# A change to a kernel

A Trainium2 kernel in raw Bass. Each change is traced through the code before it is run; then its result is given, and at the end why.

## The inputs

From the reference program:

~~~python
D_MODEL = 1024
BATCH = 1
SEQ = 1024
DEPTH = 1
GRID_W = 64
D_MIX = D_MODEL
D_CONV = D_MIX // 2
D_ATTN = D_MIX - D_CONV
HEAD_DIM = 64
N_HEADS = D_ATTN // HEAD_DIM
CONV_WIDTH = 31
NA_ROWS = 8
NA_COLS = 16
D_FF = -(-8 * D_MODEL // (3 * 256)) * 256
D_IN = 2 * D_CONV + 3 * D_ATTN
EPS = 1e-6
CHUNK = 64
POOL_WIDTH = D_MODEL // 2
POOL_WINDOWS = (2, 4, 8, 16)
N_POOL_GROUPS = len(POOL_WINDOWS)
POOL_GROUP = POOL_WIDTH // N_POOL_GROUPS
SB_WIDTH = D_MODEL - POOL_WIDTH
SB_HEAD_DIM = 64
SB_HEADS = SB_WIDTH // SB_HEAD_DIM
Q_BLOCK = 128
D_FF_2 = 4 * D_MODEL
PLE_DIM = 256
IN_WIDTH = POOL_WIDTH + 3 * SB_WIDTH
_drawn_inputs = setup_inputs
def setup_inputs(seed=0):
    out = dict(first_inputs(seed))
    for name, value in second_inputs(seed + 1).items():
        if name != "x":
            out[name + "_2"] = value
    return out
def setup_inputs(seed=0):
    import zlib
    import numpy as np
    out = dict(_drawn_inputs(seed))
    spreads = {}
    factors = {'norm1_g': 4.86,
     'q_norm_g': 8.0,
     'k_norm_g': 8.0,
     'rpb': 5.461,
     'dw_bias': 10.656,
     'conv_ln_g': 18.336,
     'conv_ln_b': 17.838,
     'norm2_g': 3.87,
     'pool_scale_2': 21.576,
     'g_ple_2': 19.654,
     'g_mix_pre_2': 8.0,
     'g_sb_2': 8.0,
     'g_mix_post_2': 8.0,
     'g_mlp_pre_2': 8.0,
     'g_mlp_post_2': 8.0}
    for name, (base, spread) in spreads.items():
        noise = np.random.default_rng([zlib.crc32(name.encode()), seed]).standard_normal(out[name].shape)
        drawn = base * np.exp(spread * noise) if base else spread * noise
        out[name] = __import__('jax').numpy.asarray(drawn.astype(out[name].dtype))
    for name, factor in factors.items():
        out[name] = (out[name] * factor).astype(out[name].dtype)
    return out
~~~

## The kernel

This version passes the check below. Parts that the changes do not touch are left out, as marked.

~~~python
import concourse.bass as bass
from concourse import mybir
from contextlib import ExitStack
T = 1024
D = 1024
P = 128
KD = D // P
H2 = T // 2
EPS = 1e-6
GRID_W, ROWS, NA_ROWS, NA_COLS = 64, 16, 8, 16
HEADS, DH = 8, 64
TAPS = 31
PADT = TAPS // 2
FF1, FF2 = 2816, 4096
G = 4
NG1, TAIL = FF1 // P // G, FF1 // P % G
NG2 = FF2 // P // G
MASKED = -1.0e30
WINDOWS = (2, 4, 8, 16)
U_GLU = 0
U_QKV = U_GLU + 8
U_OUT = U_QKV + 12
U_FF = U_OUT + 8
U_TAIL = U_FF + NG1 * 3 * G
U_POOL = U_TAIL + 2 * TAIL + 4
U_QKV2 = U_POOL + 4
U_OUT2 = U_QKV2 + 12
U_MLP = U_OUT2 + 8
U_PLEP = U_MLP + NG2 * 2 * G
U_PLEG = U_PLEP + 4
U_END = U_PLEG + 8
class Chain:
    def __init__(self, eng, sem):
        self.eng, self.sem, self.base, self.local, self.i, self.per = eng, sem, 0, 0, None, 0
    def __call__(self, ins):
        ins.then_inc(self.sem, 1)
        self.local += 1
        return self.local
    def wait(self, mark=None):
        mark = self.local if mark is None else mark
        value = self.base + mark
        self.eng.wait_ge(self.sem, value if self.i is None else self.i * self.per + value)
    def enter(self, i, per):
        self.base, self.local, self.i, self.per = self.base + self.local, 0, i, per
    def leave(self, turns):
        assert self.local == self.per, (self.local, self.per)
        self.base, self.local, self.i = self.base + turns * self.per, 0, None
def key_rows(rp):
    first = [min(max(r - NA_ROWS // 2, 0), ROWS - NA_ROWS) for r in (2 * rp, 2 * rp + 1)]
    return first[0], first[1] + NA_ROWS - first[0]
def sb_tiles():
    out = []
    for h in range(2):
        for half in range(2):
            for b in range(4 * half + 3, -1, -1):
                lo = max(0, b * P - half * H2)
                out.append((h, half, b, lo, H2 - lo))
    return out
def runs_to(tiles, n):
    return sum(b != 4 * half + 3 for _, half, b, _, _ in tiles[:n + 1])
GAINS = (("norm1", 8), ("norm2", 8), ("g_mix_pre", 8), ("g_mix_post", 8), ("g_mlp_pre", 8),
         ("g_mlp_post", 8), ("g_ple", 8), ("q_g", 1), ("k_g", 1), ("dw_bias", 4), ("ln_g", 4),
         ("ln_b", 4), ("pool_scale", 4), ("g_sb", 4))
def up32(n):
    return -(-n // 32) * 32
def gains_at():
    at, out = 0, {}
    for name, n in GAINS:
        out[name] = at
        at += n
    return out
def program(nc, x, w_glu, w_qkv, w_out, w_ff, w_ffd, w_tail, w_taild, gains, taps, rpb,
            p_t, w_in2, w_pool, w_out2, w_mlp, w_mlpd, w_plep, w_pleg, out):
    f32, f32r = mybir.dt.float32, mybir.dt.float32r
    ALU, ACT = mybir.AluOpType, mybir.ActivationFunctionType
    ctx = ExitStack()
    with ctx:
        base = 16512
        def at(name, shape, offset, dt=f32):
            return nc.alloc_sbuf_tensor_at(name, shape, dt, offset=base + offset)
        def sem(name):
            return ctx.enter_context(nc.semaphore(name))
        KB32 = 4 * KD * T
        X = at("residual", [P, KD, T], 0)
        INH = at("input_hi", [P, KD, T], KB32, f32r)
        INL = at("input_lo", [P, KD, T], 2 * KB32, f32r)
# ... lines 87 to 89 left out
        RAW = at("weight_raw", [P, 2, 1024], W0)
        WH = at("weight_hi", [P, 2, 1024], W0 + 8192, f32r)
        WL = at("weight_lo", [P, 2, 1024], W0 + 16384, f32r)
        S0 = W0 + 24576
        RS = at("token_scale", [P, T], S0)
        SQ = at("squares", [P, T], S0 + 4096)
        TA = at("work_a", [P, T], S0 + 8192)
        TB = at("work_b", [P, T], S0 + 12288)
        TC = at("work_c", [P, T], S0 + 16384)
        C0 = S0 + 20480
        IDENT = at("identity", [P, P], C0)
        MEAN = at("mean_all", [P, P], C0 + 512)
        MEANH = at("mean_head", [P, P], C0 + 1024)
        NGAIN = gains.shape[1]
        GN = at("gains_sb", [P, NGAIN], C0 + 1536)
        TP = at("taps_sb", [P, 4, TAPS], C0 + 1536 + up32(4 * NGAIN))
        C1 = C0 + 1536 + up32(4 * NGAIN) + up32(16 * TAPS)
        EPSC = at("eps_col", [P, 2], C1)
        ZERO = at("zero_col", [P, 1], C1 + 64)
        GS = at("qk_gain", [P, 2], C1 + 32)
        UP = at("glu_padded", [P, 4, T + 2 * PADT], 0)
        UW = 4 * (T + 2 * PADT)
        U4 = up32(4 * UW)
        BT = [at(f"bias_table{i}", [P, 16, GRID_W], U4 + 4096 * i) for i in range(2)]
        BI = at("bias_inner", [P, 9, GRID_W], U4 + 8192)
        SB = [at(f"scores{i}", [P, 9 * GRID_W], U4 + 8192 + 2304 * (i + 1)) for i in range(2)]
        ST = at("softmax_stats", [P, 3, 16], U4 + 8192 + 3 * 2304)
        OC = [at(f"attn_out{c}", [P, T], up32(c * UW)) for c in range(4)]
        QH, QL, KH, KL = (at(n, [P, T], QK0 + 4096 * i, f32r)
                          for i, n in enumerate(("q_hi", "q_lo", "k_hi", "k_lo")))
        V = at("v_tokens", [P, 8, P], QK0 + 16384)
        PT = [at(f"probs_t{i}", [P, 5, P], QK0 + 20480 + 2560 * i) for i in range(2)]
        Y = at("conv_out", [P, 4, T], R2)
        NEG = at("masked_tile", [P, T], R2 + 16384)
        LT = [at(f"ln_work{c}", [P, T], R2 + 16384 + 4096 * c) for c in range(4)]
        HH = at("hidden_hi", [P, G, T], R2, f32r)
        HL = at("hidden_lo", [P, G, T], R2 + 16384, f32r)
        UB = at("pool_u", [P, 4, T], R2)
        OB = [at(f"sb_out{c}", [P, T], QK0 + 16384 + 4096 * c) for c in range(4)]
        V2 = at("v2_tokens", [P, 8, P], R2 + 16384)
        NTRI = at("minus_tri", [P, P], R2 + 20480)
        NONE = at("minus_ones", [P, P], R2 + 20992)
        NMASK = at("diag_masked", [P, P], R2 + 21504)
        KEEP = at("diag_keep", [P, P], R2 + 22016)
        WP = at("w_pool_sb", [P, 4, P], R2 + 22528)
        EX = [at(f"sb_e{i}", [P, H2], R2 + 24576 + 2048 * i) for i in range(2)]
        SPH = [at(f"sb_softplus_hi{i}", [P, H2], R2 + 28672 + 2048 * i, f32r) for i in range(2)]
        SPL = [at(f"sb_softplus_lo{i}", [P, H2], S0 + 12288 + 2048 * i, f32r) for i in range(2)]
        NTRIR = at("minus_tri_r", [P, P], C1 + 96, f32r)
        RUN = [at(f"sb_running{i}", [P, H2], o) for i, o in enumerate((S0 + 4096, R2 + 22528))]
        AW = [at("sb_weights0", [P, H2], S0 + 6144), TA[:, 0:H2]]
        MM = at("branch_out", [P, KD, T], QK0)
        PPH = at("ple_in_hi", [P, 2, T], 2 * KB32, f32r)
        PPL = at("ple_in_lo", [P, 2, T], 2 * KB32 + 8192, f32r)
        GL = at("gate_lo", [P, KD, T], QK0, f32r)
        EMB = at("embedding", [P, KD, T], KB32)
        GT = at("gate_out", [P, KD, T], R2)
        PPF = at("ple_in", [P, 2, T], 2 * KB32 + 16384)
        PS = ctx.enter_context(nc.psum_tensor("ps", [P, 8, H2], f32))
        def bank(b, n=2):
            return PS[:, b:b + n, :].rearrange("p b t -> p (b t)")
# ... lines 151 to 166 left out
        RUNS = runs_to(sb_tiles(), len(sb_tiles()))
        def g(name, k=0):
            return GN[:, g_of[name] + k:g_of[name] + k + 1]
        BD = nc.dram_tensor("bias_tables", [HEADS, P, 16 * GRID_W], f32).ap()
        N_TABLE_DMAS = 2 * (HEADS + NA_COLS - 1)
        @block.sync
        def _(sp):
            def load_unit(u, slot, src, width=1024):
                if not isinstance(u, int) or u >= 2:
                    sp.wait_ge(s["w_split"], u - 1)
                sp.dma_start(RAW[:, slot, 0:width], src).then_inc(s[f"w_loaded{slot}"], 16)
            def load_units(u0, w, n, width=1024):
                with sp.Fori(0, n // 2) as i:
                    for slot in range(2):
                        load_unit(i * 2 + u0 + slot, slot, w[bass.ds(i * 2 + slot, 1), :, :]
                                  .rearrange("u p n -> (u p) n"), width)
# ... lines 183 to 202 left out
            for j in range(2):
                load_unit(U_OUT + j, j % 2, w_out[j])
            sp.wait_ge(s["mix_lo"], 8)
            for k in range(4):
                sp.dma_start(X[:, 2 * k:2 * k + 2, :], x[:, 2 * k:2 * k + 2, :]).then_inc(s[f"x_in{k}"], 16)
# ... lines 208 to 244 left out
        def _(pool):
# ... lines 246 to 259 left out
            chain.wait()
            pool_.memset(EPSC[:, 1:2], EPS).then_inc(s["consts_ready"], 1)
            def split(u, slot, turn, width=1024):
                pool.wait_ge(s[f"w_loaded{slot}"], turn)
                if not isinstance(u, int) or u >= 2:
                    pool.wait_ge(s["unit_done"], u - 1)
                raw = RAW[:, slot, 0:width]
                pool_.tensor_tensor(WH[:, slot, 0:width], raw, ZERO[:].to_broadcast([P, width]), ALU.add).then_inc(s["w_hi"], 1)
                pool.wait_ge(s["w_hi"], u + 1)
                pool_.tensor_tensor(WL[:, slot, 0:width], raw, WH[:, slot, 0:width].bitcast(f32),
                                    ALU.subtract).then_inc(s["w_split"], 1)
            def splits(u0, n, width=1024):
                with pool.Fori(0, n // 2) as i:
                    for slot in range(2):
                        split(i * 2 + (u0 + slot), slot, i * 16 + 8 * u0 + 16, width)
# ... lines 275 to 291 left out
            chain.wait()
            pool_.tensor_tensor(NTRIR[:], NTRI[:], ZERO[:].to_broadcast([P, P]), ALU.add).then_inc(s["sb_const"], 1)
            splits(U_POOL + 2, U_QKV2 - U_POOL - 2)
            tiles = sb_tiles()
            for c in range(4):
# ... lines 297 to 299 left out
                for n, (h, half, b, l0, w) in enumerate(tiles):
                    if b == 4 * half + 3:
                        continue
                    N = c * len(tiles) + n
# ... lines 304 to 314 left out
                    pool_.tensor_tensor(run[:, pl:], ZERO[:].to_broadcast([P, H2 - pl]) if top else run0[:, pl:],
                                        before, ALU.add).then_inc(s["sb_run"], 1)
            splits(U_OUT2 + 2, U_MLP - U_OUT2)
            pool.wait_ge(s["scale_ready"], 4)
# ... lines 319 to 323 left out
            def add_square(k):
                pool.wait_ge(s["sq_ready"], 6 * KD + k + 1)
                pool.wait_ge(s["sq_added"], 6 * KD + k)
                pool_.tensor_tensor(SQ[:], (TA, TB)[k % 2][:], SQ[:] if k else ZERO[:].to_broadcast([P, T]),
                                    ALU.add).then_inc(s["sq_added"], 1)
            pool.wait_ge(s["mean_done"], 2 * 6)
            for k in range(KD - 2):
# ... lines 331 to 336 left out
        Q_BESIDE = (0, 1, 4, 12, 13, 16, 23)
        @block.tensor
        def _(pe):
            mm = nc.tensor.matmul
            def unit(u, slot, b, kc=8, nc_=1, inh=INH, inl=INL, k_ready=None):
                pe.wait_ge(s["w_split"], u + 1)
                for k in range(kc):
                    if k_ready:
                        k_ready(k)
                    last = chunk(slot, b, k, kc, nc_, inh, inl)
                last.then_inc(s["unit_done"], 1)
            def chunk(slot, b, k, kc=8, nc_=1, inh=INH, inl=INL):
                n = P * nc_
                for step, (w, a) in enumerate(((WH, inh), (WH, inl), (WL, inh))):
                    for c in range(nc_):
                        for h in range(2):
                            last = mm(PS[:, b + 2 * c + h, :],
                                      w[:, slot, k * n + P * c:k * n + P * (c + 1)],
                                      a[:, k, h * H2:(h + 1) * H2],
                                      start=(k == 0 and step == 0),
                                      stop=(k == kc - 1 and step == 2))
                return last
            def first_two(u, k_ready, inh=INH, inl=INL):
                order = [(j, k) for k in range(6) for j in range(2)] + [(0, 6), (0, 7), (1, 6), (1, 7)]
                for j, k in order:
                    if k == 0:
                        pe.wait_ge(s["w_split"], u + j + 1)
                    if j == 0:
                        k_ready(k)
                    last = chunk(j, 2 * j, k, inh=inh, inl=inl)
                    if k == KD - 1:
                        last.then_inc(s["unit_done"], 1)
            def mean(mat, src, b, signal):
                for h in range(2):
                    mm(PS[:, b + h, :], mat[:], src[:, h * H2:(h + 1) * H2], start=True, stop=True)\
                        .then_inc(s[signal], 1)
            def inputs(hi0, lo0):
                def ready(k):
                    pe.wait_ge(s["split_hi"], hi0 + k + 1)
                    pe.wait_ge(s["split_lo"], lo0 + k + 1)
                return ready
# ... lines 378 to 398 left out
                def head_sum(j):
                    def at_chunk(k):
                        if k == 3 - 2 * j:
                            pe.wait_ge(s["qk_sq"], 2 * c + j + 1)
                            if c == 3 and j:
                                pe.wait_ge(s["ln_cent"], 4)
                            if c and j:
                                pe.wait_ge(s["attn_out_done"], c)
                            elif c:
                                pe.wait_ge(s["pt_sb"], 16 * c)
                            mean(MEANH, (SQ, TC)[j], 4 + 2 * j, "norm_sum")
                    return at_chunk
# ... lines 411 to 431 left out
                def turn(n):
                    _, nk = key_rows(n % 8)
                    pe.wait_ge(s["probs_scaled"], 16 * c + n + 1)
                    if n:
                        pe.wait_ge(s["pt_sb"], 16 * c + n)
                    else:
                        pe.wait_ge(s["v_ready"], c + 1)
                    for b in range(5 if nk == 9 else 4):
                        w = P if b < 4 else GRID_W
                        last = nc.tensor.transpose(PS[0:w, 4 + b // 4, (b % 4) * P:(b % 4 + 1) * P],
                                                   SB[n % 2][:, b * P:b * P + w], IDENT[:])
                    last.then_inc(s["pt_done"], 1)
                def values(n):
                    h, rp = n // 8, n % 8
                    ks, nk = key_rows(rp)
                    pe.wait_ge(s["pt_sb"], 16 * c + n + 1)
                    nb = 5 if nk == 9 else 4
                    for b in range(nb):
                        w = P if b < 4 else GRID_W
                        last = mm(PS[DH * h:DH * (h + 1), 6 + rp // 4, (rp % 4) * P:(rp % 4 + 1) * P],
                                  V[0:w, ks // 2 + b, DH * h:DH * (h + 1)], PT[n % 2][0:w, b, :],
                                  start=(b == 0), stop=(b == nb - 1), skip_group_check=True)
                    last.then_inc(s["pv_done"], 1)
# ... lines 455 to 472 left out
            for j in range(8):
# ... lines 474 to 482 left out
                else:
                    pe.wait_ge(s["aux_free"], 1)
                def mix_ready(k):
                    pe.wait_ge(s["mix_hi"], k + 1)
                    pe.wait_ge(s["mix_lo"], k + 1)
                unit(u, j % 2, 2 * (j % 4), k_ready=mix_ready if j == 0 else None)
            def scale_sum(squares):
                pe.wait_ge(s["sq_added"], squares)
                mean(MEAN, SQ, 6, "mean_done")
            def scale_left(n):
                pe.wait_ge(s["scale_ready"], n)
            def ff_group(i, u0, n_h, up, split0, first=False, ready=None, scale=0):
                for j in range(2 if first else 0, up * n_h):
                    u = i * (up * G + G) + (u0 + j)
# ... lines 497 to 515 left out
                    def hidden(k):
                        pe.wait_ge(s["ff_hi"], i * n_h + (split0 + k + 1))
                        pe.wait_ge(s["ff_lo"], i * n_h + (split0 + k + 1))
# ... lines 519 to 533 left out
            def pool_product(j):
                pe.wait_ge(s["pool_d"], j + 1)
                b = 4 + 2 * (j % 2)
                for h in range(2):
                    last = mm(PS[:, b + h, :], WP[:, j, :], UB[:, j, h * H2:(h + 1) * H2], start=True, stop=True)
                last.then_inc(s["pool_y"], 1)
            pe.wait_ge(s["sb_const"], 1)
            tile = 0
            for c in range(4):
# ... lines 543 to 551 left out
                def beside_k(k):
                    if k == 2 and c:
                        pe.wait_ge(s["sb_osq"], c)
                        mean(MEANH, TA, 0, "sb_osum")
                    elif k == 3 and c == 0:
                        for m in (2, 3):
                            pe.wait_ge(s["pool_done"], m - 1)
                            pool_product(m)
# ... lines 560 to 569 left out
                def v_by_tokens():
                    pe.wait_ge(s["bank_free"], u + 3)
                    if c:
                        pe.wait_ge(s["sb_osq"], c)
                    for b in range(8):
                        last = nc.tensor.transpose(PS[:, 6 + b // 4, (b % 4) * P:(b % 4 + 1) * P],
                                                   TC[:, b * P:(b + 1) * P], IDENT[:])
                    last.then_inc(s["v2_tr"], 1)
                def next_q(k):
                    if k == 0:
                        pe.wait_ge(s["w_split"], u + 4)
                    last = chunk((u + 3) % 2, 4, k)
                    if k == KD - 1:
                        last.then_inc(s["unit_done"], 1)
                tiles = sb_tiles()
                def z_tile(n):
                    h, half, b, lo, w = tiles[n]
                    r = DH * h
                    if n >= 4:
                        pe.wait_ge(s["sb_exp"], c * len(tiles) + n - 3)
                    for q, k_, step in ((QH, KH, 0), (QL, KH, 1), (QH, KL, 2)):
                        last = mm(PS[:, n % 4, lo:], k_[r:r + DH, b * P:(b + 1) * P],
                                  q[r:r + DH, half * H2 + lo:(half + 1) * H2],
                                  start=(step == 0), stop=(step == 2), skip_group_check=True)
                    last.then_inc(s["sb_z"], 1)
# ... lines 595 to 610 left out
                def pv_tile(n):
                    h, half, b, lo, w = tiles[n]
                    pe.wait_ge(s["sb_exp"], c * len(tiles) + n + 1)
                    if n == 0:
                        pe.wait_ge(s["v2_ready"], c + 1)
                    mm(PS[DH * h:DH * (h + 1), 6 + half, lo:], V2[:, b, DH * h:DH * (h + 1)],
                       AW[n % 2][:, lo:], start=(b == 4 * half + 3), stop=(b == 0),
                       skip_group_check=True).then_inc(s["sb_pv"], 1)
# ... lines 619 to 621 left out
                for n in range(len(tiles)):
                    if n + 2 < len(tiles):
                        z_tile(n + 2)
                    if c < 3 and n in Q_BESIDE:
                        next_q(Q_BESIDE.index(n))
                    cum_tile(n)
# ... lines 628 to 633 left out
            def mix_ready(k):
                if k == 2:
                    pe.wait_ge(s["sb_osq"], 4)
                    mean(MEANH, TA, 4, "sb_osum")
                pe.wait_ge(s["mix_hi"], 8 + k + 1)
                pe.wait_ge(s["mix_lo"], 8 + k + 1)
            pe.wait_ge(s["sb_exp"], tile)
            first_two(U_OUT2, mix_ready)
            for j in range(2, 8):
                u = U_OUT2 + j
                if j >= 4:
                    pe.wait_ge(s["bank_free"], u - 3)
                elif j == 2:
                    pe.wait_ge(s["sb_on"], 4)
                unit(u, j % 2, 2 * (j % 4))
            pe.wait_ge(s["bank_free"], U_MLP)
            scale_sum(4 * KD)
            ff_group(0, U_MLP, G, 1, NG1 * G + TAIL, first=True, ready=inputs(3 * KD, 3 * KD), scale=5)
            with pe.Fori(1, NG2) as i:
                ff_group(i, U_MLP, G, 1, NG1 * G + TAIL)
# ... lines 654 to 662 left out
                def p_ready(k):
                    pe.wait_ge(s["ple_hi"], k + 1)
                    pe.wait_ge(s["ple_lo"], k + 1)
                unit(u, m % 2, b, kc=2, nc_=2, inh=PPH, inl=PPL,
                     k_ready=p_ready if m == 0 else None)
            pe.wait_ge(s["bank_free"], U_PLEG)
            first_two(U_PLEG, inputs(4 * KD, 4 * KD), INL, GL)
            for j in range(2, 8):
                u = U_PLEG + j
                if j >= 3:
                    pe.wait_ge(s["bank_free"], u - 2)
                if j == 4:
                    scale_sum(7 * KD)
                unit(u, j % 2, 2 * (j % 3), inh=INL, inl=GL)
        @block.scalar
        def _(act):
            chain = Chain(act, s["act_chain"])
            copy = lambda out, in_, scale=1.0: act_.activation(out, in_, ACT.Copy, scale=scale)
            lnexp = "natural_log_exp_and_others"
            sq_count = [0]
            def square(src, dst):
                n = sq_count[0]
                if n >= 2:
                    act.wait_ge(s["sq_added"], n - 1)
                act_.activation(dst, src, ACT.Square).then_inc(s["sq_ready"], 1)
                sq_count[0] += 1
            def first_guess(ps, dst, wait, value, signal, scale=1.0):
                act_.preload_act_table_set(lnexp)
                for h in range(2):
                    y0 = dst[:, h * H2:(h + 1) * H2]
                    act.wait_ge(s[wait], 2 * value - 1 + h)
                    chain(act_.activation(y0, ps[:, h * H2:(h + 1) * H2], ACT.Ln, bias=EPSC[:, 0:1], scale=scale))
                    chain.wait()
                    act_.activation(y0, y0, ACT.Exp, scale=-0.5).then_inc(s[signal], 1)
            def hi(k, src, gain):
                act_.activation(INH[:, k, :], src, ACT.Identity, scale=gain).then_inc(s["split_hi"], 1)
            act.wait_ge(s["w_loaded0"], 16)
            copy(WH[:, 0, :], RAW[:, 0, :]).then_inc(s["w_hi"], 1)
            act.wait_ge(s["gains_in"], 32)
            act.wait_ge(s["consts_ready"], 1)
            for k in range(KD):
                act.wait_ge(s[f"x_in{k // 2}" if k else "x_first"], 16)
                hi(k, X[:, k, :], g("norm1", k))
                square(X[:, k, :], (TA, TB)[k % 2][:])
            first_guess(bank(6), RS[:], "mean_done", 1, "ln_exp")
            act.wait_ge(s["neg_ready"], 1)
            for h in range(HEADS):
                act.dma_start(BD[h], NEG[:]).then_inc(s["neg_out"], 16)
            def bias_windows():
                act.wait_ge(s["neg_out"], 16 * HEADS)
                rows, cols = 2 * NA_ROWS - 1, 2 * NA_COLS - 1
                half = NA_COLS // 2
                inner = GRID_W - NA_COLS + 1
                with nc.allow_non_contiguous_dma(reason="64-byte windows of the bias"):
                    for r in range(2):
                        for h in range(HEADS):
                            dst = bass.AP(tensor=BD.tensor, offset=((h * P + r * GRID_W + half) * 16 + r) * GRID_W,
                                          ap=[[16 * GRID_W + 1, inner], [GRID_W, rows], [1, NA_COLS]])
                            src = bass.AP(tensor=rpb.tensor, offset=h * rows * cols + half - 1,
                                          ap=[[0, inner], [cols, rows], [1, NA_COLS]])
                            act.dma_start(dst, src).then_inc(s["table_out"], 16)
                        for q in [*range(half), *range(half + inner, GRID_W)]:
                            start = 0 if q < half else GRID_W - NA_COLS
                            dst = bass.AP(tensor=BD.tensor, offset=((r * GRID_W + q) * 16 + r) * GRID_W + start,
                                          ap=[[P * 16 * GRID_W, HEADS], [GRID_W, rows], [1, NA_COLS]])
                            src = bass.AP(tensor=rpb.tensor, offset=start - q + NA_COLS - 1,
                                          ap=[[rows * cols, HEADS], [cols, rows], [1, NA_COLS]])
                            act.dma_start(dst, src).then_inc(s["table_out"], 16)
            for c in range(4):
                act.wait_ge(s["bank_free"], 2 * c + 1)
# ... lines 733 to 735 left out
            MIX = [Y[:, c, :] for c in range(4)] + [OC[c][:] for c in range(4)]
            def mix_hi(k, src):
                copy(INH[:, k, :], src).then_inc(s["mix_hi"], 1)
            for c in range(4):
                def head_square(j):
                    act.wait_ge(s["bank_free"], U_QKV + 3 * c + j + 1)
                    if j and c:
                        act.wait_ge(s["v_tr"], c)
                    act_.activation((SQ, TC)[j][:], (TA, TB)[j][:], ACT.Square).then_inc(s["qk_sq"], 1)
                def head_hi(j):
                    act.wait_ge(s["qk_scaled"], 2 * c + j + 1)
                    if j == 0 and c:
                        act.wait_ge(s["scores_done"], 16 * c)
                    copy((QH, KH)[j][:], (TA, TB)[j][:]).then_inc(s["qk_hi"], 1)
                head_square(0)
                if c == 3:
                    for m in range(4):
                        act.wait_ge(s["ln_cent"], m + 1)
                        act_.activation(LT[m][:], Y[:, m, :], ACT.Square).then_inc(s["ln_sq"], 1)
                first_guess(bank(4), SQ[:], "norm_sum", 2 * c + 1, "qk_y0")
                head_square(1)
                head_hi(0)
                first_guess(bank(6), TC[:], "norm_sum", 2 * c + 2, "qk_y0")
                head_hi(1)
                act.wait_ge(s["v_tr"], c + 1)
                if c:
                    act.wait_ge(s["pv_done"], 16 * c)
                copy(V[:, :, :].rearrange("p b d -> p (b d)"), bank(6)).then_inc(s["v_ready"], 1)
                for n in range(16):
                    _, nk = key_rows(n % 8)
                    w = nk * GRID_W
                    def exps(m):
                        wm = key_rows(m % 8)[1] * GRID_W
                        act.wait_ge(s["scores_max"], 16 * c + m + 1)
                        act_.activation(SB[m % 2][:, 0:wm], SB[m % 2][:, 0:wm], ACT.Exp, scale=-1.0,
                                        bias=ST[:, 0, m:m + 1], accum_out=ST[:, 1, m:m + 1])\
                            .then_inc(s["probs_done"], 1)
                    if n == 0:
                        exps(0)
                    if n < 15:
                        exps(n + 1)
                    if c == 3 and n == 1:
                        first_guess(bank(0), LT[1][:], "ln_var", 1, "ln_y0", scale=2.0)
                    if c == 3 and n == 7:
                        for m in range(4):
                            act.wait_ge(s["ln_norm"], m + 1)
                            act_.activation(Y[:, m, :], Y[:, m, :], ACT.Silu, bias=g("ln_b", m),
                                            scale=g("ln_g", m)).then_inc(s["ln_silu"], 1)
                    if c == 3 and 8 <= n < 15:
                        if n == 8:
                            act.wait_ge(s["unit_done"], U_OUT)
                            act.wait_ge(s["ln_silu"], 4)
                        mix_hi(n - 8, MIX[n - 8])
                    act.wait_ge(s["pt_done"], 16 * c + n + 1)
                    if n >= 2:
                        act.wait_ge(s["pv_done"], 16 * c + n - 1)
                    if nk == 9:
                        copy(PT[n % 2][0:GRID_W, 4, :], PS[0:GRID_W, 5, 0:P])
                    copy(PT[n % 2][:, 0:4, :].rearrange("p b q -> p (b q)"), PS[:, 4, :])\
                        .then_inc(s["pt_sb"], 1)
                act.wait_ge(s["pv_done"], 16 * (c + 1))
                act.wait_ge(s["conv_out_done"], c + 1)
                copy(OC[c][:], bank(6)).then_inc(s["attn_out_done"], 1)
            act.wait_ge(s["attn_out_done"], 4)
            mix_hi(7, OC[3][:])
            for k in range(KD):
                if k < KD - 1:
                    act.wait_ge(s["bank_free"], U_OUT + k + 1)
                    square(X[:, k, :], (TA, TB)[k % 2][:])
            act.wait_ge(s["unit_done"], U_FF)
            for k in range(KD):
                if k == 2:
                    act.wait_ge(s["bank_free"], U_FF)
                    square(X[:, KD - 1, :], (TA, TB)[(KD - 1) % 2][:])
                hi(k, X[:, k, :], g("norm2", k))
            first_guess(bank(6), RS[:], "mean_done", 2, "ln_exp")
            def ff_hi(i, u0, n_h, up, h0):
                for n in range(n_h):
                    act.wait_ge(s["bank_free"], i * (up * G + G) + (u0 + up * n + 1))
                    if up == 2:
                        act_.activation(TB[:], TA[:], ACT.Silu).then_inc(s["ff_silu"], 1)
                    else:
                        act_.activation(TB[:], TA[:], ACT.Square).then_inc(s["ff_silu"], 1)
                    if up == 2:
                        act.wait_ge(s["ff_h"], i * n_h + (h0 + n + 1))
# ... lines 821 to 829 left out
            def two_chunks(u0, name):
                for m in range(4):
                    act.wait_ge(s["bank_free"], u0 + m + 1)
                    for k in (2 * m, 2 * m + 1):
                        hi(k, X[:, k, :], g(name, k))
                    for k in (2 * m, 2 * m + 1):
                        square(X[:, k, :], (TA, TB)[k % 2][:])
            two_chunks(U_TAIL + 2 * TAIL, "g_mix_pre")
            first_guess(bank(6), RS[:], "mean_done", 3, "ln_exp")
            act_.preload_act_table_set(lnexp)
            MIX2 = [UB[:, c, :] for c in range(4)] + [OB[c][:] for c in range(4)]
            tiles = sb_tiles()
            for c in range(4):
# ... lines 843 to 847 left out
                def lse(n):
                    h, half, b, lo, w = tiles[n]
                    act.wait_ge(s["sb_z"], c * len(tiles) + n + 1)
                    if n >= 2:
                        act.wait_ge(s["sb_sp"], c * len(tiles) + n - 1)
                        act.wait_ge(s["sb_run"], c * RUNS + runs_to(tiles, n - 1))
                    e = EX[n % 2][:, lo:]
                    chain(act_.activation(e, PS[:, n % 4, lo:], ACT.Abs))
                    chain.wait()
                    chain(act_.activation(e, e, ACT.Exp, scale=-1.0))
                    chain.wait()
                    act_.activation(e, e, ACT.Ln, bias=1.0).then_inc(s["sb_lse"], 1)
# ... lines 860 to 903 left out
            def embedding(m):
                act.wait_ge(s["unit_done"], U_PLEP + m + 1)
                chain(copy(EMB[:, 2 * m, :], bank((0, 0, 4, 0)[m])))
                copy(EMB[:, 2 * m + 1, :], bank((2, 2, 6, 2)[m])).then_inc(s["bank_free"], 1)
# ... lines 908 to 919 left out
            def gate(k):
                act.wait_ge(s["unit_done"], U_PLEG + k + 1)
                act_.activation(GT[:, k, :], bank(2 * (k % 3)), ACT.Sigmoid).then_inc(s["bank_free"], 1)
# ... lines 923 to 928 left out
        def _(dve):
# ... lines 930 to 932 left out
            def add_square():
                n = added[0]
                dve.wait_ge(s["sq_ready"], n + 1)
                if n % KD:
                    dve.wait_ge(s["sq_added"], n)
                t = (TA, TB)[n % 2]
                if n % KD == 0:
                    dve_.tensor_copy(SQ[:], t[:]).then_inc(s["sq_added"], 1)
                else:
                    tt(SQ[:], SQ[:], t[:], ALU.add).then_inc(s["sq_added"], 1)
                added[0] += 1
            def refine(ps, y0, guess, n, scale=1.0):
                half = [slice(0, H2), slice(H2, T)]
                def shifted(h):
                    dve.wait_ge(s[guess], 2 * n - 1 + h)
                    return chain(stt(ps[:, half[h]], ps[:, half[h]], EPS / scale, y0[:, half[h]], ALU.add, ALU.mult))
                def scaled(h):
                    return chain(stt(ps[:, half[h]], ps[:, half[h]], -0.5 * scale, y0[:, half[h]],
                                     ALU.mult, ALU.mult))
                def last(h):
                    return stt(y0[:, half[h]], ps[:, half[h]], 1.5, y0[:, half[h]], ALU.add, ALU.mult)
                mark0 = shifted(0)
                chain.wait(mark0)
                mark0 = scaled(0)
                mark1 = shifted(1)
                chain.wait(mark0)
                chain(last(0))
                chain.wait(mark1)
                scaled(1)
                chain.wait()
                return last(1)
            def lo(k, src, gain=1.0):
                stt(INL[:, k, :], src, gain, INH[:, k, :].bitcast(f32), ALU.mult, ALU.subtract)\
                    .then_inc(s["split_lo"], 1)
            def scale_from(n):
                refine(bank(6), RS[:], "ln_exp", n).then_inc(s["scale_ready"], 1)
                dve.wait_ge(s["scale_ready"], n)
            dve.wait_ge(s["w_hi"], 1)
# ... lines 971 to 982 left out
            def conv(n):
                for _ in range(n):
                    c, t = divmod(tap[0], TAPS)
                    src = UP[:, c, t:t + T]
                    if t == 0:
                        ins = ts(Y[:, c, :], src, TP[:, c, 0:1], g("dw_bias", c), ALU.mult, ALU.add)
                    else:
                        ins = stt(Y[:, c, :], src, TP[:, c, t:t + 1], Y[:, c, :], ALU.mult, ALU.add)
                    if t == TAPS - 1:
                        ins.then_inc(s["conv_out_done"], 1)
                        dve.wait_ge(s["conv_out_done"], c + 1)
                    else:
                        chain(ins)
                        chain.wait()
                    tap[0] += 1
# ... lines 998 to 1012 left out
            MIX = [Y[:, c, :] for c in range(4)] + [OC[c][:] for c in range(4)]
            def mix_lo(k, src, n0):
                dve.wait_ge(s["mix_hi"], n0 + k + 1)
                tt(INL[:, k, :], src, INH[:, k, :].bitcast(f32), ALU.subtract).then_inc(s["mix_lo"], 1)
            for c in range(4):
                u = U_QKV + 3 * c
                if c == 3:
                    assert tap[0] == 4 * TAPS
                def evac(j, t):
                    dve.wait_ge(s["unit_done"], u + j + 1)
                    tt(t[:], bank(2 * ((u + j) % 2)), RS[:], ALU.mult).then_inc(s["bank_free"], 1)
                    dve.wait_ge(s["bank_free"], u + j + 1)
                def head_refine(j):
                    chain(refine(bank(4 + 2 * j), (SQ, TC)[j][:], "qk_y0", 2 * c + j + 1))
                def head_scale(j):
                    t = (TA, TB)[j]
                    chain.wait()
                    stt(t[:], t[:], GS[:, j:j + 1], (SQ, TC)[j][:], ALU.mult, ALU.mult).then_inc(s["qk_scaled"], 1)
                def head_lo(j):
                    dve.wait_ge(s["qk_hi"], 2 * c + j + 1)
                    tt((QL, KL)[j][:], (TA, TB)[j][:], (QH, KH)[j][:].bitcast(f32), ALU.subtract)\
                        .then_inc(s["qk_lo"], 1)
                def probs(m):
                    w = key_rows(m % 8)[1] * GRID_W
                    dve.wait_ge(s["probs_done"], 16 * c + m + 1)
                    chain(dve_.reciprocal(ST[:, 2, m:m + 1], ST[:, 1, m:m + 1]))
                    chain.wait()
                    ts(SB[m % 2][:, 0:w], SB[m % 2][:, 0:w], ST[:, 2, m:m + 1], None, ALU.mult)\
                        .then_inc(s["probs_scaled"], 1)
                if c == 3:
                    chain(tt(LT[0][:], Y[:, 0, :], Y[:, 1, :], ALU.add))
                    chain.wait()
                    chain(tt(LT[0][:], LT[0][:], Y[:, 2, :], ALU.add))
                    chain.wait()
                    tt(LT[0][:], LT[0][:], Y[:, 3, :], ALU.add).then_inc(s["ln_in"], 1)
                else:
                    conv((4, 10, 10)[c])
# ... lines 1050 to 1052 left out
                else:
                    dve.wait_ge(s["ln_mean"], 2)
                    for m in range(4):
                        stt(Y[:, m, :], bank(6), -2.0, Y[:, m, :], ALU.mult, ALU.add).then_inc(s["ln_cent"], 1)
                head_refine(0)
                evac(1, TB)
                head_scale(0)
                if c == 3:
                    for m in range(1, 4):
                        dve.wait_ge(s["ln_sq"], m + 1)
                        if m > 1:
                            dve.wait_ge(s["ln_ssq"], m - 1)
                        tt(LT[0][:], LT[0][:], LT[m][:], ALU.add).then_inc(s["ln_ssq"], 1)
                head_lo(0)
                if c < 3:
# ... lines 1068 to 1071 left out
                head_lo(1)
                evac(2, TC)
                for n in range(16):
                    h, rp = 2 * c + n // 8, n % 8
                    ks, nk = key_rows(rp)
                    w = nk * GRID_W
                    if rp == 0:
                        dve.wait_ge(s[f"bt_in{h % 2}"], 16 * (h // 2 + 1))
                        chain(dve_.tensor_copy(BI[:], BT[h % 2][:, 3:12, :]))
                        chain.wait()
                        chain(dve_.memset(BI[0:GRID_W, 8, :], MASKED))
                        chain(dve_.memset(BI[GRID_W:P, 0, :], MASKED))
                        chain.wait()
                    first = ks - 2 * rp + NA_ROWS - 1
                    bias = BI[:] if nk == 9 else BT[h % 2][:, first:first + nk, :]
                    dve.wait_ge(s["scores_done"], 16 * c + n + 1)
                    if n >= 2:
                        dve.wait_ge(s["pt_done"], 16 * c + n - 1)
                    dve_.tensor_tensor_reduce(
                        out=SB[n % 2][:, 0:w], in0=bank(2)[:, 0:w], in1=bias.rearrange("p r c -> p (r c)"),
                        scale=-1.0, scalar=3.0e38, op0=ALU.add, op1=ALU.min,
                        accum_out=ST[:, 0, n:n + 1]).then_inc(s["scores_max"], 1)
                    if c < 3:
                        conv(1)
                    elif n == 2:
                        refine(bank(0), LT[1][:], "ln_y0", 1, scale=2.0).then_inc(s["aux_free"], 1)
                        dve.wait_ge(s["aux_free"], 1)
                    elif 3 <= n < 7:
                        tt(Y[:, n - 3, :], Y[:, n - 3, :], LT[1][:], ALU.mult).then_inc(s["ln_norm"], 1)
                    elif n >= 9:
                        mix_lo(n - 9, MIX[n - 9], 0)
                    probs(n)
            mix_lo(7, OC[3][:], 0)
            for k in range(KD):
                dve.wait_ge(s["unit_done"], U_OUT + k + 1)
                dve.wait_ge(s[f"x_in{k // 2}"], 32)
                tt(X[:, k, :], bank(2 * (k % 4)), X[:, k, :], ALU.add).then_inc(s["bank_free"], 1)
                if 0 < k < KD - 1:
                    add_square()
            for k in range(KD):
                dve.wait_ge(s["split_hi"], KD + k + 1)
                lo(k, X[:, k, :], g("norm2", k))
                if k < 2:
                    add_square()
            scale_from(2)
            def ff_lo(i, u0, n_h, up, h0, target, ff_first=False, after=None, beside=None):
                per = up * G + G
                for n in range(n_h):
                    b = 4 * (n % 2) if up == 2 else 2 * (n % 4)
                    dve.wait_ge(s["unit_done"], i * per + (u0 + up * n + 1))
                    if not (ff_first and n == 0):
                        dve.wait_ge(s["ff_silu"], i * n_h + (h0 + n))
                        dve.wait_ge(s["ff_lo"], i * n_h + (h0 + n))
                    if up == 2:
                        tt(TA[:], bank(b), RS[:], ALU.mult).then_inc(s["bank_free"], 1)
                        dve.wait_ge(s["bank_free"], i * per + (u0 + up * n + 1))
                        dve.wait_ge(s["unit_done"], i * per + (u0 + up * n + 2))
# ... lines 1129 to 1134 left out
                    else:
                        stt(TA[:], bank(b), 0.0, RS[:], ALU.max, ALU.mult).then_inc(s["bank_free"], 1)
                        dve.wait_ge(s["bank_free"], i * per + (u0 + up * n + 1))
                        dve.wait_ge(s["ff_silu"], i * n_h + (h0 + n + 1))
# ... lines 1139 to 1141 left out
                for m in range(4):
                    dve.wait_ge(s["unit_done"], i * per + (u0 + up * n_h + m + 1))
                    for c in range(2):
                        dst = target[:, 2 * m + c, :]
                        src = bank(4 * (m % 2) + 2 * c)
                        if after == "fill":
                            ins = dve_.tensor_copy(dst, src)
                        else:
                            ins = tt(dst, src, dst, ALU.add)
                        if c == 0:
                            ins.then_inc(s["ff_acc"], 1)
# ... lines 1153 to 1156 left out
            def tail_lo(m):
                if m:
                    add_square()
                for k in (2 * m, 2 * m + 1):
                    dve.wait_ge(s["split_hi"], 2 * KD + k + 1)
                    lo(k, X[:, k, :], g("g_mix_pre", k))
                add_square()
# ... lines 1164 to 1173 left out
            def pool_in(j):
                dve.wait_ge(s["unit_done"], U_POOL + j + 1)
                tt(UB[:, j, :], bank(2 * (j % 4)), RS[:], ALU.mult).then_inc(s["bank_free"], 1)
                dve.wait_ge(s["bank_free"], U_POOL + j + 1)
            def pooled(j):
# ... lines 1179 to 1188 left out
                chain.wait()
                stt(UB[:, j, :], src, 1.0 / w, UB[:, j, :], ALU.mult, ALU.subtract).then_inc(s["pool_d"], 1)
                dve.wait_ge(s["pool_d"], j + 1)
            def pool_out(j):
                dve.wait_ge(s["pool_y"], j + 1)
                ts(UB[:, j, :], bank(4 + 2 * (j % 2)), g("pool_scale", j), None, ALU.mult).then_inc(s["pool_done"], 1)
# ... lines 1195 to 1204 left out
            for c in range(4):
                u = U_QKV2 + 3 * c
                def evac2(j, t, b, u=u):
                    dve.wait_ge(s["unit_done"], u + j + 1)
                    stt(t[:], bank(b), DH ** -0.5 if j == 0 else 1.0, RS[:],
                        ALU.mult, ALU.mult).then_inc(s["bank_free"], 1)
                    dve.wait_ge(s["bank_free"], u + j + 1)
# ... lines 1212 to 1224 left out
                for n in range(len(tiles)):
                    h, half, b, l0, w = tiles[n]
                    N = c * len(tiles) + n
# ... lines 1228 to 1248 left out
                chain.wait()
                stt(OB[c][:], OB[c][:], g("g_sb", c), TB[:], ALU.mult, ALU.mult).then_inc(s["sb_on"], 1)
                dve.wait_ge(s["sb_on"], c + 1)
            mix_lo(7, OB[3][:], 8)
            dve.wait_ge(s["mix_lo"], 16)
            for k in range(KD):
                dve.wait_ge(s["unit_done"], U_OUT2 + k + 1)
# ... lines 1256 to 1282 left out
            def p_and_squares(m):
                if m == 0:
                    for k in range(2):
                        dve.wait_ge(s["ple_hi"], k + 1)
                        tt(PPL[:, k, :], PPF[:, k, :], PPH[:, k, :].bitcast(f32), ALU.subtract)\
                            .then_inc(s["ple_lo"], 1)
                add_square()
                if m:
                    add_square()
# ... lines 1292 to 1296 left out
            for k in range(KD):
                chain(stt(MM[:, k, :], MM[:, k, :], g("g_mlp_post", k), RS[:], ALU.mult, ALU.mult))
                chain.wait()
                tt(X[:, k, :], X[:, k, :], MM[:, k, :], ALU.add).then_inc(s["post_x"], 1)
                dve.wait_ge(s["post_x"], KD + k + 1)
                if k:
# ... lines 1303 to 1312 left out
            for k in range(KD):
                dve.wait_ge(s["bank_free"], U_PLEG + k + 1)
                chain(tt(GT[:, k, :], GT[:, k, :], EMB[:, k, :], ALU.mult))
                chain.wait()
                tt(X[:, k, :], X[:, k, :], GT[:, k, :], ALU.add).then_inc(s["ple_out"], 1)
def units(w, k_chunks, cols):
    k, n = w.shape
    w = w.reshape(k // (P * k_chunks), k_chunks, P, n // cols, cols)
    return w.transpose(0, 3, 2, 1, 4).reshape(-1, P, k_chunks * cols)
def columns(*vectors):
    import numpy as np
    return np.concatenate([v.reshape(-1, P).T for v in vectors], axis=1)
def kernel(x, norm1_g, w_in, q_norm_g, k_norm_g, rpb, dw_kernel, dw_bias, conv_ln_g, conv_ln_b, w_out,
# ... lines 1326 to 1331 left out
    def interleave(*ws):
        return np.stack(ws, axis=1).reshape(-1, *ws[0].shape[1:])
    def chunks(a):
        return a.T.reshape(-1, P, T).transpose(1, 0, 2)
# ... lines 1336 to 1365 left out
    for name, a in arrays.items():
        arrays[name] = a = np.ascontiguousarray(a)
        aps[name] = nc.dram_tensor(name, a.shape, mybir.dt.from_np(a.dtype), kind="ExternalInput").ap()
    aps["out"] = nc.dram_tensor("out", (P, KD, T), mybir.dt.float32, kind="ExternalOutput").ap()
# ... lines 1370 to 1374 left out
~~~

## The check

Each version is built for the chip and then run in the instruction-level simulator with its race detector on. The run must end, and the outputs must be finite and agree with the reference within bounds. A version can fail by a data race, a semaphore race, a deadlock, NaN or inf, wrong values, a read of memory that it has not written, or a refusal by the build. The simulator fills memory that was never written with NaN and refuses most reads of bytes that still belong to an earlier tile.

## Change 1, to the kernel above

~~~diff
--- before.py
+++ after.py
@@ -686,9 +686,9 @@
                     act.wait_ge(s["sq_added"], n - 1)
                 act_.activation(dst, src, ACT.Square).then_inc(s["sq_ready"], 1)
                 sq_count[0] += 1
-            def first_guess(ps, dst, wait, value, signal, scale=1.0):
+            def first_guess(ps, dst, wait, value, signal, scale=1.0, halves=(0, 1)):
                 act_.preload_act_table_set(lnexp)
-                for h in range(2):
+                for h in halves:
                     y0 = dst[:, h * H2:(h + 1) * H2]
                     act.wait_ge(s[wait], 2 * value - 1 + h)
                     chain(act_.activation(y0, ps[:, h * H2:(h + 1) * H2], ACT.Ln, bias=EPSC[:, 0:1], scale=scale))
@@ -774,18 +774,20 @@
                         exps(0)
                     if n < 15:
                         exps(n + 1)
-                    if c == 3 and n == 1:
-                        first_guess(bank(0), LT[1][:], "ln_var", 1, "ln_y0", scale=2.0)
-                    if c == 3 and n == 7:
+                    if c == 3 and n in (1, 2):
+                        first_guess(bank(0), LT[1][:], "ln_var", 1, "ln_y0", scale=2.0, halves=(n - 1,))
+                    if c == 3 and n == 10:
                         for m in range(4):
                             act.wait_ge(s["ln_norm"], m + 1)
                             act_.activation(Y[:, m, :], Y[:, m, :], ACT.Silu, bias=g("ln_b", m),
                                             scale=g("ln_g", m)).then_inc(s["ln_silu"], 1)
-                    if c == 3 and 8 <= n < 15:
-                        if n == 8:
+                    if c == 3 and n >= 10:
+                        if n == 10:
                             act.wait_ge(s["unit_done"], U_OUT)
                             act.wait_ge(s["ln_silu"], 4)
-                        mix_hi(n - 8, MIX[n - 8])
+                        mix_hi(n - 10, MIX[n - 10])
+                if c == 3:
+                    mix_hi(6, MIX[6])
                     act.wait_ge(s["pt_done"], 16 * c + n + 1)
                     if n >= 2:
                         act.wait_ge(s["pv_done"], 16 * c + n - 1)
@@ -1093,15 +1095,24 @@
                         accum_out=ST[:, 0, n:n + 1]).then_inc(s["scores_max"], 1)
                     if c < 3:
                         conv(1)
-                    elif n == 2:
-                        refine(bank(0), LT[1][:], "ln_y0", 1, scale=2.0).then_inc(s["aux_free"], 1)
-                        dve.wait_ge(s["aux_free"], 1)
-                    elif 3 <= n < 7:
-                        tt(Y[:, n - 3, :], Y[:, n - 3, :], LT[1][:], ALU.mult).then_inc(s["ln_norm"], 1)
-                    elif n >= 9:
-                        mix_lo(n - 9, MIX[n - 9], 0)
+                    elif 3 <= n < 6:
+                        if n == 3:
+                            dve.wait_ge(s["ln_y0"], 2)
+                            chain(stt(bank(0), bank(0), EPS / 2.0, LT[1][:], ALU.add, ALU.mult))
+                        elif n == 4:
+                            chain(stt(bank(0), bank(0), -1.0, LT[1][:], ALU.mult, ALU.mult))
+                        else:
+                            stt(LT[1][:], bank(0), 1.5, LT[1][:], ALU.add, ALU.mult).then_inc(s["aux_free"], 1)
+                            dve.wait_ge(s["aux_free"], 1)
+                        if n < 5:
+                            chain.wait()
+                    elif 6 <= n < 10:
+                        tt(Y[:, n - 6, :], Y[:, n - 6, :], LT[1][:], ALU.mult).then_inc(s["ln_norm"], 1)
+                    elif n >= 11:
+                        mix_lo(n - 11, MIX[n - 11], 0)
                     probs(n)
-            mix_lo(7, OC[3][:], 0)
+            for k in range(5, KD):
+                mix_lo(k, MIX[k], 0)
             for k in range(KD):
                 dve.wait_ge(s["unit_done"], U_OUT + k + 1)
                 dve.wait_ge(s[f"x_in{k // 2}"], 32)
~~~

### Trace

1. The diff, hunk by hunk.
 - ACT, `first_guess`: new parameter `halves=(0, 1)`, and the loop becomes `for h in halves`.
 - ACT, attention loop: the LN guess on `bank(0)` and `LT[1]` is split over n = 1 and n = 2. The `Silu` block moves from n = 7 to n = 10. `mix_hi` moves from 8 <= n < 15 to n >= 10, with indices n - 10.
 - ACT, same hunk: two lines are inserted, `if c == 3:` at 16 columns and `mix_hi(6, MIX[6])` at 20 columns, ahead of the `pt_done` wait.
 - DVE, attention loop: `refine` on `bank(0)` is replaced by three whole-width `stt` at n = 3, 4, 5. `ln_norm` moves to n = 6..9 and `mix_lo` to n = 11..15.
 - DVE, after the loop: `mix_lo(7, ...)` becomes `for k in range(5, KD)`.

2. `first_guess` with the default. Other callers pass no `halves`, so they run h = 0, 1 as before. For the LN call, n = 1 gives `halves=(0,)` and waits `ln_var` >= 1; n = 2 gives `(1,)` and waits `ln_var` >= 2. Each posts one `ln_y0`, 2 in all, which matches `dve.wait_ge(s["ln_y0"], 2)`. The table set is preloaded twice, which costs time only.

3. DVE replacement arithmetic. With v the variance before scaling by 2 and y the guess, the old form computes (v + EPS/2)*y, then times -0.5*2.0 = -1.0 and y, then (that + 1.5)*y. The new three instructions compute the same. The in1 of each is `LT[1]` in SBUF and the other tensor is PSUM, so one PSUM input per instruction. After the first two comes `chain.wait()`; the third is followed by `dve.wait_ge(s["aux_free"], 1)`. `bank(0)` over two banks has the same form as the `bank(6)` operands of `evac`-style code. The two halves of `ln_y0` are both waited for before the first read. This part holds.

4. `ln_norm` counts. DVE n = 6, 7, 8, 9 post 1..4. ACT at n = 10 waits 1..4 and posts `ln_silu` 4. But ACT's exps at n = 9 needs `scores_max` for m = 10, and at n = 10 m = 11. DVE at n = 9 posts `ln_norm` 4 after its reduce, before `probs(9)`, and nothing there depends on ACT's `Silu`. The order is consistent.

5. Mix indices. ACT n = 10..15 cover k = 0..5, then 6 after the loop, and `mix_hi(7, OC[3][:])` remains. DVE n = 11..15 cover k = 0..4, then 5, 6, 7. Total 8 on each side. `mix_lo(4)` at n = 15 waits `mix_hi` >= 5, which ACT posts at n = 14. The counts close, provided ACT reaches these trips.

6. Indentation of the inserted lines. In ACT, `for n in range(16):` stands at 16 columns and its body at 20. The new line `if c == 3:` stands at 16, so it ends the body of the n loop. The lines that follow keep 20 columns:
 `mix_hi(6, MIX[6])`
 `act.wait_ge(s["pt_done"], 16 * c + n + 1)`
 `if n >= 2: act.wait_ge(s["pv_done"], 16 * c + n - 1)`
 `if nk == 9: copy(PT[n % 2][0:GRID_W, 4, :], ...)`
 `copy(PT[n % 2][:, 0:4, :]..., PS[:, 4, :]).then_inc(s["pt_sb"], 1)`
 All of them are now the body of `if c == 3:`, outside the n loop. Question: does the evacuation of the transposed probabilities still run per tile? It does not. For c = 0, 1, 2 it runs zero times; for c = 3 it runs once, with n = 15 left over from the loop. Python accepts this: `n` and `nk` are bound after the loop.

7. Who else posts `pt_sb`? The printed code has a single increment, the copy above. Formerly it fired 16 times per c, 64 in total. Now it would fire once, and only at c = 3.

8. The run at c = 0. PE `turn(0)` waits `probs_scaled` >= 1 and `v_ready` >= 1, both reachable: ACT copies `V` and posts `v_ready`, and runs exps(0) after `scores_max` 1. `turn(0)` posts `pt_done` 1. PE `turn(1)` waits `pt_sb` >= 1, and `values(0)` waits `pt_sb` >= 16*0 + 0 + 1 = 1. Either blocks for ever, since no earlier instruction raises `pt_sb`. The order of the calls in the PE loop is in left-out lines, as is `scores`, but both printed functions need the same value.

9. The other engines. DVE at n = 2 waits `pt_done` >= 1, which is met. At n = 3 it waits `pt_done` >= 2, which needs `turn(1)`: never. ACT at n = 0 issues exps(0), exps(1); n = 1 exps(2); n = 2 exps(3), which waits `scores_max` >= 4, which DVE n = 3 would post: never. Even past the loop ACT waits `pv_done` >= 16 before `OC[0]`, and `pv_done` comes only from `values`. The cycle is ACT on DVE, DVE on PE, PE on `pt_sb`, with the ACT copy absent from the stream at c = 0.

10. Could a race be met before the stall? The removed waits on ACT go with the copies they guarded. Up to the stall, exps touches `SB[m % 2]` only after `scores_max` m + 1. DVE overwrites `SB[0]` at n = 2 only after `pt_done` 1, so after `turn(0)` has read it. `turn(0)` writes banks 4 and 5, and `v_ready` comes from a read of `bank(6)`; no new access appears in banks 4 to 7. `PT` is neither written nor read, as `values(0)` never passes its wait. No uninitialised read is reached.

11. Build-time refusal. `chain.leave` asserts counts in dynamic loops, and the changed code sits in Python loops without `enter` in view. The extra operands are slices of existing tensors. Nothing printed refuses it.

12. Weighing. The LN rearrangement is sound by counts. The misplaced dedent removes the `pt_sb` increments of c = 0, and this is certain on every schedule and met in the first attention pass. The forecast is a deadlock: PE stuck on `pt_sb` >= 1, then DVE on `pt_done` >= 2 and ACT on `scores_max` >= 4.

Verdict before the run: it deadlocks (chance of passing: 2 in 100).

### Result

The version deadlocked.

~~~text
DeadlockException: Deadlock detected!
simulate(): machine quiescent with 35 timeline(s) still parked — deadlock:
  core 0 I-11621: parked on SemWait { wait: SyncWait { sync_type: semaphore, id: 134, ant_name: Some("scores_done"), wait_mode: sem_ge_imm, wait_value: Some(4), wait_reg: None }, receive_overhead_ns: 11 }
  core 0 I-166: parked on SemWait { wait: SyncWait { sync_type: semaphore, id: 135, ant_name: Some("scores_max"), wait_mode: sem_ge_imm, wait_value: Some(8), wait_reg: None }, receive_overhead_ns: 0 }
  core 0 I-1956: parked on SemWait { wait: SyncWait { sync_type: semaphore, id: 139, ant_name: Some("pt_sb"), wait_mode: sem_ge_imm, wait_value: Some(1), wait_reg: None }, receive_overhead_ns: 29 }
  core 0 I-582: parked on SemWait { wait: SyncWait { sync_type: semaphore, id: 104, ant_name: Some("unit_done"), wait_mode: sem_ge_reg, wait_value: None, wait_reg: Some("Pool_tmp_579") }, receive_overhead_ns: 35 }
  core 0 I-9609: parked on SemWait { wait: SyncWait { sync_type: semaphore, id: 135, ant_name: Some("scores_max"), wait_mode: sem_ge_imm, wait_value: Some(4), wait_reg: None }, receive_overhead_ns: 8 }
[cut]
~~~

## Trying a fix

Steps 6 to 8 found it: PE's `pt_sb` >= 1 is the root, and ACT's `scores_max` >= 4 is in step 9. DVE stops one wait earlier, at `scores_done` >= 4. The list is cut. The `pt_sb` copy must rejoin the loop, with `mix_hi(6, ...)` after it.

~~~diff
--- before.py
+++ after.py
@@ -787,6 +787,4 @@
                             act.wait_ge(s["ln_silu"], 4)
                         mix_hi(n - 10, MIX[n - 10])
-                if c == 3:
-                    mix_hi(6, MIX[6])
                     act.wait_ge(s["pt_done"], 16 * c + n + 1)
                     if n >= 2:
@@ -796,4 +794,6 @@
                     copy(PT[n % 2][:, 0:4, :].rearrange("p b q -> p (b q)"), PS[:, 4, :])\
                         .then_inc(s["pt_sb"], 1)
+                if c == 3:
+                    mix_hi(6, MIX[6])
                 act.wait_ge(s["pv_done"], 16 * (c + 1))
                 act.wait_ge(s["conv_out_done"], c + 1)
~~~

The copy runs 16 times per `c` again, so `pt_sb` reaches 64. `mix_hi` still goes 0 to 5 in the loop, 6 after it and 7 last, eight in all, matching DVE's `mix_lo`. The later `Silu` and the three `stt` now run for the first time; their printed waits close without a cycle. The main risk is a left-out PE wait that depended on the old places. Chance of passing: 88 in 100.

The patched version passed the check.

The run confirms the forecast: the patched version ends with outputs within bounds, and the moved `Silu` and the three `stt` also pass the check. It was not run on a chip. The patch cures the fault and gives up no part of the change: `mix_hi(6, MIX[6])` still follows the loop. The two hunks were only run together. The risk in left-out TensorE waits did not show in this run.

## Why change 1 failed

The rule comes from the code: a wait needs an increment that the program issues, and one that does not itself depend on that wait. Before the change the indentation alone protected these lines: the copy and its increment stood in the body of `for n in range(16):`, so each tile issued one. A chip would hang too (not run): the Trainium skill's page on debugging hangs names unsatisfiable semaphore waits as a usual cause.

The trace in hindsight. The forecast before the first run was right, by the real cause. Steps 6 to 8 decided it and hold.

Step 9 is false in "At n = 3 it waits `pt_done` >= 2" as the place where VectorE stops. In that trip the code first waits `scores_done` >= 16*0 + 3 + 1 = 4, and the message shows that wait parked. Step 12 repeats it in "DVE on `pt_done` >= 2".

Step 10 is false in "`turn(0)` writes banks 4 and 5". `key_rows(0)` gives nk = 8, so b runs 0 to 3 and only bank 4 is written.

Step 8 left open the call order and `scores`. The message does not say which call issued the parked `pt_sb` wait. The passing run of the patched version shows that putting the increments back, with the later LN and mix code kept, is enough for the check.

To carry over. When a diff inserts a dedented block in the middle of a Python loop that emits instructions, check which following lines it captures. Then count the increments they issue per pass against the waits.
